# A change to a kernel

A Trainium2 kernel in Tile. Each change is traced through the code before it is run; then its result is given, and at the end why.

## The inputs

From the reference program:

~~~python
D_MODEL = 1024
BATCH = 1
SEQ = 1024
DEPTH = 1
CHUNK = 64
N_META = 16
Q_BLOCK = 128
N_PAD = Q_BLOCK - N_META
PREFIX = N_PAD + N_META
MIX_WIDTH = D_MODEL
RET_HEADS = 4
RET_DV = (MIX_WIDTH // 2) // RET_HEADS
RET_DK = RET_DV // 2
FOX_HEADS = 8
FOX_DH = (MIX_WIDTH // 2) // FOX_HEADS
D_FF = 2816
CONV_W = 3
ROPE_BASE = 10000.0
EPS = 1e-6
NEG = -1e30
RET_QK = RET_HEADS * RET_DK
RET_V = RET_HEADS * RET_DV
FOX_W = FOX_HEADS * FOX_DH
SPLIT_POINTS = (RET_QK, 2 * RET_QK, 2 * RET_QK + RET_V, 2 * RET_QK + 2 * RET_V,
                2 * RET_QK + 2 * RET_V + FOX_W, 2 * RET_QK + 2 * RET_V + 2 * FOX_W,
                2 * RET_QK + 2 * RET_V + 3 * FOX_W)
IN_WIDTH = 2 * RET_QK + 2 * RET_V + 3 * FOX_W + FOX_HEADS
kernel_name = "hymba_retention_fox_convffn_block"
_drawn_inputs = setup_inputs
def setup_inputs(seed: int = 0) -> dict:
    key = jax.random.key(seed)
    ks = jax.random.split(key, 13)
    f32 = jnp.float32
    return {
        "x": jax.random.normal(ks[0], (BATCH, SEQ, D_MODEL), f32),
        "meta_tokens": jax.random.normal(ks[1], (N_META, D_MODEL), f32),
        "attn_norm_g": 1.0 + 0.02 * jax.random.normal(ks[2], (DEPTH, D_MODEL), f32),
        "w_in": jax.random.normal(ks[3], (DEPTH, D_MODEL, IN_WIDTH), f32) * D_MODEL ** -0.5,
        "fox_forget_b": jax.random.uniform(ks[4], (DEPTH, FOX_HEADS), f32, 1.0, 5.0),
        "ret_norm_g": 1.0 + 0.02 * jax.random.normal(ks[5], (DEPTH, RET_V), f32),
        "w_out": jax.random.normal(ks[6], (DEPTH, MIX_WIDTH, D_MODEL), f32) * MIX_WIDTH ** -0.5,
        "ffn_norm_g": 1.0 + 0.02 * jax.random.normal(ks[7], (DEPTH, D_MODEL), f32),
        "w_up": jax.random.normal(ks[8], (DEPTH, D_MODEL, 2 * D_FF), f32) * D_MODEL ** -0.5,
        "conv_w": jax.random.normal(ks[9], (DEPTH, CONV_W, D_FF), f32) * CONV_W ** -0.5,
        "conv_b": 0.02 * jax.random.normal(ks[10], (DEPTH, D_FF), f32),
        "w_down": jax.random.normal(ks[11], (DEPTH, D_FF, D_MODEL), f32) * D_FF ** -0.5,
        "final_norm_g": 1.0 + 0.02 * jax.random.normal(ks[12], (D_MODEL,), f32),
    }
def setup_inputs(seed=0):
    import zlib
    import numpy as np
    out = dict(_drawn_inputs(seed))
    spreads = {}
    factors = {'attn_norm_g': 2.919,
     'ret_norm_g': 6.514,
     'ffn_norm_g': 4.136,
     'conv_b': 6.086,
     'final_norm_g': 2.891}
    for name, (base, spread) in spreads.items():
        noise = np.random.default_rng([zlib.crc32(name.encode()), seed]).standard_normal(out[name].shape)
        drawn = base * np.exp(spread * noise) if base else spread * noise
        out[name] = __import__('jax').numpy.asarray(drawn.astype(out[name].dtype))
    for name, factor in factors.items():
        out[name] = (out[name] * factor).astype(out[name].dtype)
    return out
~~~

## The kernel

This version passes the check below. Parts that the changes do not touch are left out, as marked.

~~~python
from contextlib import ExitStack, nullcontext
import numpy as np
import concourse.bass as bass
import concourse.tile as tile
from concourse import mybir
from concourse.bass import bass_isa
from concourse._compat import with_exitstack
F32 = mybir.dt.float32
F32R = mybir.dt.float32r
AF = mybir.ActivationFunctionType
ALU = mybir.AluOpType
PSUM = bass.MemoryType.PSUM
DRAM = bass.MemoryType.DRAM
P = 128
NM = 16
NF = 1024
NT = NM + NF
Q0 = 14
NQ = NT - Q0
KT = 8
NH_R = 4
NH_F = 8
NFT = 22
EPS = 1e-6
NEG = -1e30
CH_T = [(0, 346), (346, 348), (694, 346)]
CH_Q = [(0, 342), (342, 342), (684, 342)]
TT = [(0, NM)] + [(NM + P * j, P) for j in range(8)]
KTILES = [(P * j, min(P, NT - P * j)) for j in range(9)]
S_AG, S_FG, S_LG, S_RG = 0, 8, 16, 24
S_CW, S_CB, S_FB, S_END = 28, 94, 116, 124
FX = {}
_off = 0
for _p in range(4):
    for _n in ("fv", "fq", "fk"):
        FX[f"{_n}{_p}"] = _off
        _off += KT * P
for _h in range(4):
    FX[f"rg{_h}"] = _off
    _off += KT * P
RVW = [520, 512]
CHUNKS = [(14, 242), (256, 256), (512, 256), (768, 272)]
CW = 272
XG = [0, NM + 256, NM+512, NM+768, NT]
# ... lines 45 to 48 left out
GL = [0, 0, 1, 1]
W1 = [1, 1, 1, 1, 1, 1, 1, 1]
XB = 4
RV = 3
LW = [[max(0, q + n - max(q, P * j)) for j in range(9) if P * j < q + n] for q, n in CHUNKS]
GRP = 2
NATIVE = (2, 3)
NA = 6
NB_ = 0
RB = 2
AHEAD = 1
ND = CHUNKS[3][0] - Q0
GP = 3
WARM = 9
WAB = 2
W0P = 3
NM_ = 2
SCALE = [[], [], [0, 1], [4, 5]]
# ... lines 67 to 73 stand in the diff
@with_exitstack
def tile_hymba_block(ctx, tc, xt, wrv0, wrv1, wft, wout, wup, wdn, small, cst, rope, dtab, out):
    nc = tc.nc
    act, dve, pool, pe, sp = nc.scalar, nc.vector, nc.gpsimd, nc.tensor, nc.sync
    def f(t):
        return t.bitcast(F32)
    def mk(es, name, bufs=1, **kw):
        return es.enter_context(tc.tile_pool(name=name, bufs=bufs, reuse_waits="tile", **kw))
    cp = mk(ctx, "const")
    dr = ctx.enter_context(tc.tile_pool(name="dram", bufs=1, space=DRAM))
    eps_ = ExitStack()
    pj = mk(eps_, "psj", 3, space=PSUM)
    pq = mk(eps_, "psq", 3, space=PSUM)
    pv = mk(eps_, "psv", 2, space=PSUM)
    names = {id(pj): "psj", id(pq): "psq", id(pv): "psv"}
    mix_d = [dr.tile([P, NQ], F32, name=f"mix{k}") for k in range(KT)]
    def bank(pl):
        n = names[id(pl)]
        return pl.tile([P, 512], F32, tag=n, name=n)
    sm = cp.tile([P, S_END], F32, name="sm")
    idf = cp.tile([P, P], F32, name="idf")
# ... lines 95 to 100 stand in the diff
    rT = cp.tile([9, P], F32, name="rT")
    def split(hi, lo, src, eng_lo):
        act.copy(hi, src)
        eng_lo.tensor_tensor(lo, src, f(hi), op=ALU.subtract)
    def rstd(d, n, src, scale, pl):
        pc, fc = (104, 10) if n == NT else (114, 9)
        ps = bank(pl)
        for c in range(fc):
            pe.matmul(ps[:pc, c:c + 1], lhsT=src[:, c::fc], rhs=ones, start=True, stop=True)
        r = cp.tile([P, 10], F32, tag="rst", name="rst", bufs=2)
        act.activation(r[:pc, :fc], ps[:pc, :fc], AF.Sqrt, bias=epsc[:pc], scale=scale)
        dve.reciprocal(r[:pc, :fc], r[:pc, :fc])
        sp.dma_start(d.rearrange("o (p c) -> (o p) c", c=fc), r[:pc, :fc])
    sp_ = mk(ctx, "st", 2)
    wa = ExitStack()
    xp = mk(wa, "xp")
    xh = xp.tile([P, KT, NT], F32R, name="xh")
    xl = xp.tile([P, KT, NT], F32R, name="xl")
    rb = xp.tile([P, NT], F32, name="rb")
    wf = mk(wa, "wf", 2)
    wge = ExitStack()
    wg = mk(wge, "wg", 2)
    def stage(nm, dt=F32):
        return sp_.tile([P, NT], dt, tag="st", name=nm)
    def load_ft(name, eng_lo, after=None):
        off = FX[name]
        hs, ls = [], []
        for half in range(2):
            raw = wf.tile([P, 520], F32, tag="raw", name="f_raw", bufs=RB)[:, :512]
            with tc.issue_after(after.ins) if after is not None else nullcontext():
                sp.dma_start(raw, wft[:, off + half * 512:off + (half + 1) * 512])
            h = wg.tile([P, 4, P], F32R, tag="fh", name="f_hi")
            l = wg.tile([P, 4, P], F32R, tag="fl", name="f_lo")
            split(h, l, raw.rearrange("p (a b) -> p a b", b=P), eng_lo)
            hs.append(h)
            ls.append(l)
        return hs, ls
    def proj_t(unit, chunks, t0):
        hs, ls = unit
        pss = [bank(pj) for _ in chunks]
        for k in range(KT):
            w_h, w_l = hs[k // 4][:, k % 4, :], ls[k // 4][:, k % 4, :]
            for i, (w_, x_) in enumerate(((w_h, xh), (w_h, xl), (w_l, xh))):
                for ps, (a, n) in zip(pss, chunks):
                    pe.matmul(ps[:, :n], lhsT=w_, rhs=x_[:, k, t0 + a:t0 + a + n],
                              start=(k == 0 and i == 0), stop=(k == KT - 1 and i == 2))
        return pss
    def proj_n(wt, k, ps, t0, c0, w):
        w_h, w_l = wt[k]
        x_h, x_l = xh[:, k, t0:t0 + P], xl[:, k, t0:t0 + P]
        pe.matmul(ps[:, :w], lhsT=x_h, rhs=w_h[:, c0:c0 + w], start=(k == 0), stop=False)
        pe.matmul(ps[:, :w], lhsT=x_h, rhs=w_l[:, c0:c0 + w], start=False, stop=False)
        pe.matmul(ps[:, :w], lhsT=x_l, rhs=w_h[:, c0:c0 + w], start=False, stop=(k == KT - 1))
    def load_rv(p, wr, pool_, k):
        w = RVW[p]
        raw = pool_.tile([P, 520], F32, tag="raw", name="rv_raw", bufs=RV)
        sp.dma_start(raw[:, :w], (wrv0, wrv1)[p][:, k * w:(k + 1) * w])
        h = wr.tile([P, 520], F32R, tag="rh", name="rv_hi", bufs=8)
        l = wr.tile([P, 520], F32R, tag="rl", name="rv_lo", bufs=8)
        split(h[:, :w], l[:, :w], raw[:, :w], (dve if RVE == "dve" or (RVE == "mix" and k % 2) else pool) if p == 0 else (dve, pool)[W1[k]])
        return h, l
    def forget_gates(bb, z):
        n = 9 * NH_F
        zf = z.rearrange("p a b -> p (a b)")
        t1, t2, t3, t4 = [bb.tile([P, n], F32, tag=f"fg{i}", name=f"fg{i}") for i in range(4)]
        dve.scalar_tensor_tensor(t1, zf, -1.0, zf, op0=ALU.mult, op1=ALU.max)
        act.activation(t1, t1, AF.Exp, scale=-1.0)
        dve.tensor_scalar(t2, t1, 1.0, None, op0=ALU.add)
        dve.tensor_scalar(t3, t2, -1.0, None, op0=ALU.add)
        dve.tensor_scalar(t4, t3, 0.0, None, op0=ALU.is_equal)
        act.activation(t2, t2, AF.Ln)
        dve.tensor_tensor(t2, t2, t4, op=ALU.add)
        dve.tensor_tensor(t3, t3, t4, op=ALU.add)
        dve.reciprocal(t3, t3)
        dve.tensor_tensor(t1, t1, t3, op=ALU.mult)
        dve.tensor_tensor(t1, t1, t2, op=ALU.mult)
        dve.tensor_scalar(t2, zf, 0.0, None, op0=ALU.min)
        dve.tensor_tensor(t2, t2, t1, op=ALU.subtract)
        tri = bb.tile([P, 2 * P], F32, tag="tri", name="tri")
        sp.dma_start(tri, cst[:, P:3 * P])
        ps = bank(pq)
# ... lines 182 to 184 left out
        cp_ = bb.tile([P, n], F32, tag="fg1", name="cp")
        dve.tensor_scalar(cs, ps[:, :n], -1.0, None, op0=ALU.mult)
        dve.tensor_copy(cp_, ps[:, n:2 * n])
        for j in range(1, 8):
            c = slice(NH_F * j, NH_F * (j + 1))
            dve.tensor_tensor(cp_[:, c], cp_[:, c], cp_[:, NH_F * (j - 1):NH_F * j], op=ALU.add)
        dve.tensor_tensor(cs[:, NH_F:], cs[:, NH_F:], cp_[:, :n - NH_F], op=ALU.subtract)
        pst = bank(pq)
        ct = bb.tile([P, 2 * P], F32, tag="tri", name="ct")
        for i in range(3):
            c_ = bb.tile([P, n], F32R, tag="fg0", name="cpc")
            dve.tensor_copy(c_, cs)
            if i < 2:
                dve.tensor_tensor(cs, cs, f(c_), op=ALU.subtract)
            pe.transpose(pst[:n, :P], f(c_), idf)
            act.copy(ct[:n, :P], pst[:n, :P])
            sp.dma_start(c_d[i:i + 1, :].rearrange("o (r p) -> (o r) p", p=P), ct[:n, :P])
    def retention(p, wt, ps_first):
        rw = RVW[p] - 256
        ots = [gp.tile([P, NQ], F32, tag="g", name="ot") for _ in range(2)]
        dts = []
        for s in range(2):
            dt = bk.tile([P, 514], F32, tag="dt", name="dt", bufs=2)
            sp.dma_start(dt, dtab[2 * p + s])
            dts.append(dt)
        rss = [bb.tile([P, P], F32, tag="rs", name="rs", bufs=2) for _ in range(2)]
        r2s = [None, None]
        if p == 0:
            z = bk.tile([P, 9, NH_F], F32, tag="z", name="z")
            pool.memset(z, 200.0)
        ev = [0]
        for b in range(4):
# ... lines 217 to 219 left out
            qs = Q0 if b == 0 else T0
# ... lines 221 to 223 left out
            for j in js:
# ... lines 225 to 227 left out
                if ps_first is not None and b == 0:
                    ps = ps_first[0][j]
                else:
                    ps = bank(pj)
                    for k in range(KT):
# ... lines 233 to 235 left out
                if p == 0:
                    dve.scalar_tensor_tensor(z[:r, j, :], ps[:r, 256:264], rj[:r, j:j + 1], sm[:r, S_FB:S_FB + 8],
                                             op0=ALU.mult, op1=ALU.add)
# ... lines 239 to 242 left out
                dve.tensor_tensor(t1[:r], y[:r], cw.unsqueeze(2).to_broadcast([r, 4, 2, 32]), op=ALU.mult)
                dve.tensor_tensor(t2[:r, :, 0, :], y[:r, :, 1, :], sw[:, :, 0, :], op=ALU.mult)
                dve.tensor_tensor(t2[:r, :, 1, :], y[:r, :, 0, :], sw[:, :, 1, :], op=ALU.mult)
                dve.tensor_tensor(t1[:r], t1[:r], t2[:r], op=ALU.add)
# ... lines 247 to 272 left out
            for j in js:
# ... lines 274 to 284 left out
                dve.scalar_tensor_tensor(vn[:r, :, 1, :], v3, rj[:r, j:j + 1], f(vn)[:r, :, 0, :],
                                         op0=ALU.mult, op1=ALU.subtract)
            keys = ([(0, qs)] if b == 0 else []) + [(2 * b + 1, T0), (2 * b + 2, T0 + P)]
            for s in range(2):
# ... lines 289 to 293 left out
                for (j, q_) in keys:
                    t0, r = TT[j]
                    n = g1 - q_
                    ps = bank(pq)
# ... lines 298 to 304 left out
                    dve.tensor_tensor(sf[:r, :n], ps[:r, :n], d, op=ALU.mult)
                    split(sh[:r, :n], sl[:r, :n], sf[:r, :n], pool)
                    shs.append(sh)
                    sls.append(sl)
                po = bank(pv)
                first = True
                if b > 0:
                    r2 = r2s[s]
                    pe.matmul(po[:, :nq_], lhsT=r2, rhs=q2[:, :nq_], start=True, stop=False)
                    pe.matmul(po[:, :nq_], lhsT=r2[hs_], rhs=ql[hs_, :nq_], start=False, stop=False)
                    first = False
                for i, (j, q_) in enumerate(keys):
                    r = TT[j][1]
                    n = g1 - q_
                    o_ = po[:, q_ - qs:nq_]
                    pe.matmul(o_, lhsT=vns[j][:r, s, 0, :], rhs=shs[i][:r, :n], start=first, stop=False)
                    pe.matmul(o_, lhsT=vns[j][:r, s, 1, :], rhs=shs[i][:r, :n], start=False, stop=False)
                    pe.matmul(o_, lhsT=vns[j][:r, s, 0, :], rhs=sls[i][:r, :n], start=False, stop=(i == len(keys) - 1))
                    first = False
                act.copy(ots[s][:, qs - Q0:qs - Q0 + nq_], po[:, :nq_])
                if b < 3:
                    pu = bank(pv)
                    for i, j in enumerate(js):
# ... lines 328 to 333 left out
                    act.copy(tmp[hs_], pu[ls_, 0:P])
                    if b == 0:
                        dve.tensor_tensor(R[hs_], pu[hs_, 0:P], tmp[hs_], op=ALU.add)
                    else:
                        g256 = float((1.0 - 2.0 ** (-5 - h)) ** 256)
                        dve.scalar_tensor_tensor(R[hs_], R[hs_], g256, pu[hs_, 0:P], op0=ALU.mult, op1=ALU.add)
                        dve.tensor_tensor(R[hs_], R[hs_], tmp[hs_], op=ALU.add)
                    dve.tensor_tensor(R[hs_], R[hs_], pu[hs_, P:256], op=ALU.add)
                    r2 = bb.tile([P, P], F32R, tag=f"r2{s}", name="r2", bufs=2)
                    act.copy(r2[hs_], R[hs_])
                    dve.tensor_tensor(r2[ls_], R[hs_], f(r2)[hs_], op=ALU.subtract)
# ... lines 345 to 347 left out
        def fin():
            for s in range(2):
                h = 2 * p + s
                sq = bb.tile([P, NQ], F32, tag="rsq", name="rsq")
                act.activation(sq, ots[s], AF.Square)
                if RP[p]:
                    rs_ = bb.tile([P, NQ], F32, tag="rss", name="rss")
                    pool.partition_all_reduce(rs_, sq, P, bass_isa.ReduceOp.add)
                    sp.dma_start(ro_d[h], rs_[0:1, :])
                    r = cp.tile([P, 10], F32, tag="rst", name="rst", bufs=2)
# ... lines 358 to 360 left out
                    dve.reciprocal(r[:114, :9], r[:114, :9])
                    sp.dma_start(ro2, r[:114, :9])
                else:
                    rstd(ro_d[h], NQ, sq, 1.0 / P, pv)
                if p == 1:
                    sp.dma_start(mix_d[h], ots[s])
# ... lines 367 to 369 left out
    eg = ExitStack()
    gp = mk(eg, "gp", 2, side="right")
    ra = ExitStack()
    wr = mk(ra, "wr")
    bk = mk(ra, "bk")
    sp.dma_start(sm, small)
    pool.memset(ones, 1.0)
    pool.memset(epsc, EPS)
    warm = cp.tile([P, 1], F32, name="warm")
    act.activation(warm, ones, AF.Sqrt)
    xs_ = ExitStack()
    xsp = mk(xs_, "xsp", 3)
    acc = stage("acc")
    XW = max(b - a for a, b in zip(XG, XG[1:]))
# ... lines 384 to 387 left out
    for _ in range(WARM):
        pe.matmul(bank(pv), lhsT=zt[:, 0:P], rhs=zt[:, P:], start=True, stop=True)
    pool.memset(r9, 0.0)
    ps_first = ([bank(pj) for _ in range(3)], [bank(pq) for _ in range(3)])
    def load_x(k, gi):
# ... lines 393 to 395 left out
        lx.append(sp.dma_start(xs, xt[:, k * NT + c0:k * NT + c1]))
        if gi == 0:
            wt0.append(load_rv(0, wr, xsp, k))
        g = sm[:, S_AG + k:S_AG + k + 1]
        act.activation(xh[:, k, c0:c1], xs, AF.Copy, scale=g)
        dve.scalar_tensor_tensor(xl[:, k, c0:c1], xs, g, f(xh)[:, k, c0:c1], op0=ALU.mult, op1=ALU.subtract)
        if k == 0:
            act.activation(acc[:, c0:c1], xs, AF.Square)
        else:
            sq = xsp.tile([P, XW], F32, tag="sqx", name="sq", bufs=2)[:, :n]
            if XS[gi] == 0:
                dve.tensor_tensor(sq, xs, xs, op=ALU.mult)
            elif XS[gi] == 1:
                pool.tensor_tensor(sq, xs, xs, op=ALU.mult)
            else:
                act.activation(sq, xs, AF.Square)
            (dve if XAD[gi] == 0 else pool).tensor_tensor(acc[:, c0:c1], acc[:, c0:c1], sq, op=ALU.add)
    def rt_cols(tiles, dst, c0):
        ps = bank(pv)
        for i, (t0, r) in enumerate(tiles):
            m = min(P, NT - t0)
            pe.matmul(ps[:m, i:i + 1], lhsT=acc[:, t0:t0 + m], rhs=ones, start=True, stop=True)
        n = len(tiles)
        parts = [(P, 0, n)] if tiles[-1][0] + P <= NT else [(P, 0, n - 1), (tiles[-1][1], n - 1, n)]
        for m, i, e in parts:
            r_ = dst[:m, c0 + i:c0 + e]
            act.activation(r_, ps[:m, i:e], AF.Sqrt, bias=epsc[:m], scale=1.0 / 1024)
            dve.reciprocal(r_, r_)
    for k in range(KT):
        load_x(k, 0)
        if k == KT - 1:
            rt_cols(TT[:3], rts[0], 0)
        for j in range(3):
            proj_n(wt0, k, ps_first[0][j], TT[j][0], 0, 264)
        for j in range(3):
            proj_n(wt0, k, ps_first[1][j], TT[j][0], 264, 256)
    for gi in range(1, len(rts)):
        for k in range(KT):
            load_x(k, gi)
# ... lines 435 to 440 stand in the diff
            dve.tensor_copy(r9[:, XT[i]:XT[i + 1]], r[:, XT[i]:XT[i + 1]])
        rb_d = dr.tile([1, NT], F32, name="rb_d")
        ps = bank(pv)
        pe.transpose(ps[:9, :P], r9, idf)
        act.copy(rT, ps[:9, :P])
        sp.dma_start(rb_d[:, 0:NM], rT[0:1, 0:NM])
        sp.dma_start(rb_d[:, NM:].rearrange("o (j p) -> (o j) p", p=P), rT[1:9, :])
        sp.dma_start(rb, rb_d.to_broadcast([P, NT]))
    xs_.close()
    bb = mk(ra, "bb")
    fin, ots = retention(0, wt0, ps_first)
    mixg_d = [dr.tile([P, NQ], F32, name=f"mixg{h}") for h in range(7)]
    def gate(h, gt, o, late=False):
        for ps, (a, n) in zip(proj_t(load_ft(f"rg{h}", (dve, pool)[GL[h]], lx[-1] if h == 0 else None), CH_Q, Q0), CH_Q):
            dve.tensor_tensor(gt[:, a:a + n], ps[:, :n], rb[:, Q0 + a:Q0 + a + n], op=ALU.mult)
        act.activation(gt, gt, AF.Silu)
        if late:
            sp.dma_start(o, ro_d[h].to_broadcast([P, NQ]))
            dve.tensor_tensor(gt, gt, o, op=ALU.mult)
            sp.dma_start(o, mix_d[h])
        dve.scalar_tensor_tensor(gt, gt, sm[:, S_RG + h:S_RG + h + 1], o, op0=ALU.mult, op1=ALU.mult)
        sp.dma_start(mixg_d[h] if late else mix_d[h], gt)
    def scale_rows(k):
# ... lines 464 to 470 stand in the diff
    wt1 = [load_rv(1, wr, bb, k) for k in range(KT)]
    gate(1, stage("gate")[:, :NQ], ots[1])
    retention(1, wt1, None)[0]()
    for k in range(2):
        scale_rows(k)
    ra.close()
    wge.close()
    eg.close()
    eps_.close()
    ef = ExitStack()
    pS = mk(ef, "psS", 3, space=PSUM)
    pO, pj = (mk(ef, n, 2, space=PSUM) for n in ("psO", "psD"))
    pT = mk(ef, "psT", 1, space=PSUM)
# ... lines 484 to 498 stand in the diff
        o = 64 - 64 * s
        pool.memset(f(kB[s])[o:o + 32], 1.0)
        pool.memset(f(kB[s])[o + 32:o + 64], 0.0)
# ... lines 502 to 515 stand in the diff
    def w_dma(u):
        if u < len(units_w):
            off = FX[units_w[u]]
            raws[u] = []
            for hf in range(2):
                raw = wf.tile([P, 520], F32, tag="raw", name="f_raw", bufs=RB)[:, :512]
                sp.dma_start(raw, wft[:, off + hf * 512:off + (hf + 1) * 512])
                raws[u].append(raw)
    def w_split(u):
        if u < len(units_w):
            wts[u] = []
            for raw in raws.pop(u):
                h = wg.tile([P, 4, P], F32R, tag="fh", name="f_hi")
                l = wg.tile([P, 4, P], F32R, tag="fl", name="f_lo")
                split(h, l, raw.rearrange("p (a b) -> p a b", b=P), dve)
                wts[u].append((h, l))
    def v_tiles(vst, p, g0):
        js = range(g0, min(9, g0 + 4))
        r = KTILES[g0][1]
        T = bank(pT)
        for j in js:
            pe.transpose(T[:r, (j - g0) * P:(j - g0 + 1) * P], vst[:, P * j:P * j + r], idf)
        src = T[:r, :len(js) * P].rearrange("p (j s e) -> p j s e", s=2, e=64)
        hi, lo = vaH[p % 2][:r, g0:g0 + len(js), 0::2, :], vaL[p % 2][:r, g0:g0 + len(js), 0::2, :]
# ... lines 540 to 552 stand in the diff
            kind, i_ = nm[:2], int(nm[2])
            w_dma(u + 1)
# ... lines 555 to 561 stand in the diff
                st = st[:, :NQ] if kind == "rg" else st
            for ci, (a, n) in enumerate(chunks):
                ps = bank(pj)
                for k in range(KT):
                    w_h, w_l = (t[:, k % 4, :] for t in wts[u][k // 4])
                    for i, (w_, x_) in enumerate(((w_h, xh), (w_h, xl), (w_l, xh))):
                        pe.matmul(ps[:, :n], lhsT=w_, rhs=x_[:, k, t0 + a:t0 + a + n],
                                  start=(k == 0 and i == 0), stop=(k == KT - 1 and i == 2))
                        yield 160
# ... lines 571 to 577 stand in the diff
                else:
                    dve.tensor_tensor(st[:, a:a + n], ps[:, :n], rbs, op=ALU.mult)
                if ci == 0:
                    w_split(u + 1)
# ... lines 582 to 588 stand in the diff
    dup = [None]
    def prep_k(h):
        p, s = divmod(h, 2)
        h_, o_ = HS[s], HS[1 - s]
        prep_c(h)
        act.copy(kB[s][h_], kst[p][h_])
        dve.tensor_tensor(k1[s][o_], kst[p][h_], f(kB[s])[h_], op=ALU.subtract)
        sp.dma_start(f(k1[s])[h_], f(kB[s])[h_])
    def prep_c(h):
        s = h % 2
        o = 64 - 64 * s
        cd = c_d.rearrange("i (j h p) -> i j h p", h=NH_F, p=P)
        sp.dma_start(f(kB[s])[o:o + 3, 0:NM], cd[:, 0, h, 0:NM])
        sp.dma_start(f(kB[s])[o:o + 3, NM:].rearrange("i (j p) -> i j p", p=P), cd[:, 1:9, h, :])
    def prep_q(h):
        p, s = divmod(h, 2)
        h_, o_ = HS[s], HS[1 - s]
        c = slice(Q0, NT)
        act.copy(q1[s][h_, c], qst[p][h_, c])
        sp.dma_start(f(qm[s])[h_, c], f(q1[s])[h_, c])
        dve.tensor_tensor(qB[s][h_, c], qst[p][h_, c], f(q1[s])[h_, c], op=ALU.subtract)
        dup[0] = sp.dma_start(f(q1[s])[o_, c], f(q1[s])[h_, c])
    def max_step(h, j):
        s = h % 2
        t0, R = KTILES[j]
        q_ = Q0 if j == 0 else 0
        w = min(NT, P * j + P)
        for ci, a in enumerate(range(0, w, 512)):
            n = min(512, w - a)
            last = a + n == w
            ps = bank(pS)
            pe.matmul(ps[:R - q_, :n], lhsT=qm[s][:, t0 + q_:t0 + R], rhs=kB[s][:, a:a + n], start=True, stop=not last)
            if last:
                pe.matmul(ps[:R - q_, n - R:n], lhsT=msk[:, q_:R], rhs=idr[:, :R], start=False, stop=True)
            dve.tensor_reduce(mxs[s][:R - q_, j, ci:ci + 1], ps[:R - q_, :n], axis=mybir.AxisListType.X, op=ALU.max)
    def max_end(h):
        s = h % 2
        mf = fp.tile([P, 9], F32, tag="mf", name="mf", bufs=2)
        dve.tensor_reduce(mf, mxs[s], axis=mybir.AxisListType.X, op=ALU.max)
        m2 = fp.tile([P, 2, 9], F32R, tag="m2", name="m2", bufs=2)
        dve.tensor_scalar(m2[:, 0, :], mf, -1.0, None, op0=ALU.mult)
        dve.scalar_tensor_tensor(m2[:, 1, :], mf, -1.0, f(m2)[:, 0, :], op0=ALU.mult, op1=ALU.subtract)
        return m2
    def max_rows(h, m2):
        s = h % 2
        T = bank(pT)
        pe.transpose(T[:18, :P], f(m2).rearrange("p a b -> p (a b)"), idf)
        mr = fp.tile([18, P], F32, tag="mr", name="mr", bufs=2)
        act.copy(mr, T[:18, :P])
        sp.dma_start(md[s].rearrange("i (j p) -> (i j) p", p=P), mr)
        o = 64 - 64 * s + 3
        sp.dma_start(f(qB[s])[o:o + 2, Q0:P], md[s][:, 0:P - Q0])
        dup[0] = sp.dma_start(f(qB[s])[o:o + 2, P:NT], md[s][:, P:NT])
    def head_units(h):
        us = []
        for ci, (qs, qn) in enumerate(CHUNKS):
            cur, w = [], 0
            for i, (t0, r) in enumerate(KTILES):
                if t0 >= qs + qn:
                    break
                q0 = max(qs, t0)
                n = qs + qn - q0
                if w + n > 512:
                    us.append((h, ci, cur))
                    cur, w = [], 0
                cur.append((i, q0, n, w))
                w += n
            us.append((h, ci, cur))
        return us
    units = [u for h in range(NH_F) for u in head_units(h)]
    NU = len(units) // NH_F
    pt, po_ = {}, {}
    def part_s(t):
        h, ci, parts = units[t]
        s = h % 2
        ps = bank(pS)
        pf = fp.tile([P, 512], F32, tag="pf", name="pf", bufs=3)
        P2 = fp.tile([P, 2, 512], F32R, tag="P2", name="P2", bufs=4)
        spans = []
        for (i, q0, n, off) in parts:
            t0, r = KTILES[i]
            diag = q0 < t0 + r
            for e, (k_, q_) in enumerate(((k1, q1), (kB, qB))):
                pe.matmul(ps[:r, off:off + n], lhsT=k_[s][:, t0:t0 + r], rhs=q_[s][:, q0:q0 + n],
                          start=(e == 0), stop=(e == 1 and not diag))
            if diag:
                m = t0 + r - q0
                pe.matmul(ps[:r, off:off + m], lhsT=idr[:, :r], rhs=msk[:, q0 - t0:r], start=False, stop=True)
            if spans and spans[-1][0] == r:
                spans[-1][2] = off + n
            else:
                spans.append([r, off, off + n])
        for r, a, b in spans:
            act.activation(pf[:r, a:b], ps[:r, a:b], AF.Exp)
        for r, a, b in spans:
            act.copy(P2[:r, 0, a:b], pf[:r, a:b])
        pt[t] = (P2, pf, spans)
    def part_d(t):
        P2, pf, spans = pt[t]
        for r, a, b in spans:
            dve.tensor_tensor(P2[:r, 1, a:b], pf[:r, a:b], f(P2)[:r, 0, a:b], op=ALU.subtract)
    o_t = {}
    def part_v(t):
        h, ci, parts = units[t]
        p, s = divmod(h, 2)
        qs, qn = CHUNKS[ci]
        P2 = pt.pop(t)[0]
        last_u = t + 1 == len(units) or units[t + 1][:2] != (h, ci)
        if (h, ci) not in po_:
            po_[h, ci] = bank(pO)
        po = po_[h, ci]
        for x, (i, q0, n, off) in enumerate(parts):
            r = KTILES[i][1]
            vH = vaH[p % 2][:r, i, s:s + 2, :].rearrange("p a b -> p (a b)")
            vL = vaL[p % 2][:r, i, s:s + 2, :].rearrange("p a b -> p (a b)")
            fin = last_u and x == len(parts) - 1
            for e, (v_, P_) in enumerate(((vH, 0), (vH, 1), (vL, 0))):
                pe.matmul(po[:, q0 - qs:qn], lhsT=v_, rhs=P2[:r, P_, off:off + n],
                          start=(i == 0 and e == 0), stop=(fin and e == 2))
# ... lines 708 to 743 stand in the diff
    with tc.manual_schedule(engines=ENG):
        w_dma(0)
        w_split(0)
        run(2 * U + 1)
# ... lines 748 to 764 stand in the diff
                mid = (done[0] + want) // 2
                run(mid)
            elif h == 6 and at == 0:
# ... lines 768 to 780 stand in the diff
                        prep_q(h + 1)
                    if at == 1 and h > 0:
                        prep_k(h + 1)
                    for j in range(9):
                        if SPLIT[j] == at:
                            max_step(h + 1, j)
                    if at == SPLIT[8]:
# ... lines 788 to 837 stand in the diff
    wu = mk(fh, "wu", 3, side="right")
    fw = mk(ctx, "fw")
    rb2 = fw.tile([P, NQ], F32, name="rb2")
    sp.dma_start(rb2, rb2d.to_broadcast([P, NQ]))
    def up(ft):
        hs, ls = [], []
        for half in range(2):
            raw = wu.tile([P, 1024], F32, tag="raw", name="u_raw", bufs=1)
            sp.dma_start(raw, wup[ft, :, half * 1024:(half + 1) * 1024])
            h = wu.tile([P, 4, 2, P], F32R, tag="uh", name="u_hi")
            l = wu.tile([P, 4, 2, P], F32R, tag="ul", name="u_lo")
            split(h.rearrange("p a b c -> p (a b c)"), l.rearrange("p a b c -> p (a b c)"), raw, pool)
            hs.append(h)
            ls.append(l)
        def mm(ab, pss, chunks, t0):
            for k in range(KT):
                wh_, wl_ = hs[k // 4][:, k % 4, ab, :], ls[k // 4][:, k % 4, ab, :]
                for i, (w_, hl) in enumerate(((wh_, 0), (wh_, 1), (wl_, 0))):
                    for ps, (a, n) in zip(pss, chunks):
                        pe.matmul(ps[:, :n], lhsT=w_, rhs=hss[k][:, hl, t0 + a:t0 + a + n],
                                  start=(k == 0 and i == 0), stop=(k == KT - 1 and i == 2))
        pa = [bank(pj) for _ in CH_Q]
        mm(0, pa, CH_Q, 0)
        at = fw.tile([P, NQ], F32, tag="at", name="at")
        for ps, (a, n) in zip(pa, CH_Q):
            dve.tensor_tensor(at[:, a:a + n], ps[:, :n], rb2[:, a:a + n], op=ALU.mult)
        cw = [sm[:, S_CW + 22 * i + ft:S_CW + 22 * i + ft + 1] for i in range(3)]
        ca = fw.tile([P, NF], F32, tag="ca", name="ca")
        act.activation(ca, at[:, 0:NF], AF.Copy, scale=cw[0])
        dve.scalar_tensor_tensor(ca, at[:, 1:1 + NF], cw[1], ca, op0=ALU.mult, op1=ALU.add)
        dve.scalar_tensor_tensor(ca, at[:, 2:2 + NF], cw[2], ca, op0=ALU.mult, op1=ALU.add)
        act.activation(ca, ca, AF.Silu, bias=sm[:, S_CB + ft:S_CB + ft + 1])
        chb = [(0, 512), (512, 512)]
        pb = [bank(pv) for _ in chb]
        mm(1, pb, chb, 2)
        bt = fw.tile([P, NF], F32, tag="bt", name="bt")
        for ps, (a, n) in zip(pb, chb):
            dve.tensor_tensor(bt[:, a:a + n], ps[:, :n], rb2[:, 2 + a:2 + a + n], op=ALU.mult)
        dve.tensor_tensor(bt, bt, ca, op=ALU.mult)
        u = fw.tile([P, 2, NF], F32R, tag="u", name="u", bufs=2)
        act.copy(u[:, 0, :], bt)
        dve.tensor_tensor(u[:, 1, :], bt, f(u)[:, 0, :], op=ALU.subtract)
        wraw = fw.tile([P, 1024], F32, tag="draw", name="d_raw")
        sp.dma_start(wraw, wdn[ft])
        wh = fw.tile([P, 1024], F32R, tag="dh", name="d_hi", bufs=2)
        wl = fw.tile([P, 1024], F32R, tag="dl", name="d_lo", bufs=2)
        split(wh, wl, wraw, pool)
        return u, wh, wl
    def down(sts, c0, n, d):
        ps = bank(pq)
        for i, (u, wh, wl) in enumerate(sts):
            w_h, w_l = wh[:, d * P:(d + 1) * P], wl[:, d * P:(d + 1) * P]
            pe.matmul(ps[:, :n], lhsT=w_h, rhs=u[:, 0, c0:c0 + n], start=(i == 0), stop=False)
            pe.matmul(ps[:, :n], lhsT=w_h, rhs=u[:, 1, c0:c0 + n], start=False, stop=False)
            pe.matmul(ps[:, :n], lhsT=w_l, rhs=u[:, 0, c0:c0 + n], start=False, stop=(i == len(sts) - 1))
        hsl = H[d][:, 2 + c0:2 + c0 + n]
        dve.tensor_tensor(hsl, hsl, ps[:, :n], op=ALU.add)
    prev = []
    for ft in range(NFT):
        prev.append(up(ft))
        if 0 < ft < NFT - 1:
            for d in range(KT):
                for c0 in (0, 512):
                    down(prev[:1], c0, 512, d)
            prev.pop(0)
    fh.close()
    es = mk(ctx, "es", 2, side="right")
# ... lines 905 to 907 left out
    def emit(c0, n, ci, pr):
        if OUTE[ci]:
            prs = es.tile([P, 512], F32, tag="prs", name="prs")[:, :n]
            act.copy(prs, pr)
        m = 512 // n
        for d in range(KT):
# ... lines 914 to 916 left out
            hsl = H[d][:, 2 + c0:2 + c0 + n]
            g = sm[:, S_LG + d:S_LG + d + 1]
            if OUTE[ci] & (1 << d):
                act.activation(ot, hsl, AF.Copy, scale=g)
                pool.tensor_tensor(ot, ot, prs, op=ALU.mult)
            else:
                dve.scalar_tensor_tensor(ot, hsl, g, pr, op0=ALU.mult, op1=ALU.mult)
            if d % m == m - 1:
                sp.dma_start(out[(d + 1 - m) * P:(d + 1) * P, c0:c0 + n].rearrange("(a p) n -> p a n", p=P), o2)
    for ci, (c0, n) in enumerate(FCH):
        ac = es.tile([P, 512], F32, tag="ac", name="ac3")[:, :n]
        for d in range(KT):
            down(prev, c0, n, d)
            hsl = H[d][:, 2 + c0:2 + c0 + n]
            if d == 0:
                act.activation(ac, hsl, AF.Square)
            else:
                sq = es.tile([P, 512], F32, tag="sq4", name="sq4", bufs=4)[:, :n]
                act.activation(sq, hsl, AF.Square)
                last = (pool if SUME[ci] & (1 << d) else dve).tensor_tensor(ac, ac, sq, op=ALU.add)
        ps = bank(pj)
# ... lines 938 to 942 left out
        dve.reciprocal(r, r)
        pr = bank(pv)[:, :n]
        for j in range(m):
            dg = es.tile([P, P], F32, tag="dg", name="dg", bufs=4)
            dve.tensor_scalar(dg, idf, r[:, j:j + 1], None, op0=ALU.mult)
            pe.matmul(pr[:, j * P:(j + 1) * P], lhsT=on, rhs=dg, start=True, stop=True)
        outs.append((c0, n, ci, pr))
        if ci in (0, len(FCH) - 1):
            while outs:
                with tc.issue_after(last.ins):
                    emit(*(outs.pop(0)))
def _tables():
    f64 = np.float64
    inv = (np.float32(1.0) / (np.float32(10000.0) ** (np.arange(32, dtype=np.float32) / np.float32(32)))).astype(np.float32)
    t = np.arange(NT)
# ... lines 958 to 962 left out
    for p in range(2):
# ... lines 964 to 967 left out
        row = np.concatenate([cw.reshape(NT, 128), sw.reshape(NT, 256)], 1)
        for j, (t0, r) in enumerate(TT):
            rope[p, :r, j] = row[t0:t0 + r]
    dtab = np.zeros((NH_R, P, 514), np.float32)
    n = np.arange(P)
    for h in range(NH_R):
# ... lines 974 to 979 left out
        k, q = np.arange(NM)[:, None], np.arange(Q0, Q0 + 258)[None, :]
# ... lines 981 to 986 left out
def _pack(inputs):
    a = {k: np.asarray(v) for k, v in inputs.items()}
    tr = lambda w: w.reshape(-1, P, w.shape[1]).transpose(1, 0, 2)
    xt = tr(np.concatenate([a["meta_tokens"], a["x"][0]], 0).T)
# ... lines 991 to 995 left out
    base = {"rg": 1024, "fq": 1536, "fk": 2048, "fv": 2560}
    wft = np.concatenate([pk(c(base[n[:2]] + 128 * int(n[2]), 128)) for n in FX], 1)
    wo = a["w_out"][0].reshape(8, P, 8, P).transpose(2, 1, 0, 3).reshape(8, P, 1024)
# ... lines 999 to 1001 left out
    sm = np.concatenate([v(a["attn_norm_g"][0]), v(a["ffn_norm_g"][0]), v(a["final_norm_g"]), v(a["ret_norm_g"][0])]
# ... lines 1003 to 1020 left out
~~~

## The check

Each version is built for the chip and then run in the instruction-level simulator with its race detector on. The run must end, and the outputs must be finite and agree with the reference within bounds. A version can fail by a data race, a semaphore race, a deadlock, NaN or inf, wrong values, a read of memory that it has not written, or a refusal by the build. The simulator fills memory that was never written with NaN and refuses most reads of bytes that still belong to an earlier tile. Tile gives a tile its slot at its first write; tiles of one tag take their slots in the order in which the code first writes them, while other ready work may be reordered; a deadlock over slots is found when the kernel is built.

## Change 1, to the kernel above

~~~diff
--- before.py
+++ after.py
@@ -67,7 +67,7 @@
 SC6 = 1
 SCP = 0
 FIN = 1
-RP = [1, 1]
+RP = [1, 0]
 FCH = [(0, 512), (512, 256), (768, 256)]
 SUME = [255, 0, 0]
 OUTE = [127, 8, 66]
@@ -95,6 +95,7 @@
     idr = cp.tile([P, P], F32R, name="idr")
     ones = cp.tile([P, 1], F32, name="ones")
     epsc = cp.tile([P, 1], F32, name="epsc")
+    msk = cp.tile([P, P], F32R, name="msk")
     c_d = dr.tile([3, 9 * NH_F * P], F32, name="c_d")
     rts = [cp.tile([P, 9], F32, name=f"rts{i}") for i in range(len(XG) - 1)]
     r9 = cp.tile([P, 9], F32, name="r9")
@@ -435,6 +436,11 @@
         rt_cols(TT[XT[gi]:XT[gi + 1]], rts[gi], XT[gi])
     sp.dma_start(idf, cst[:, 0:P])
     dve.tensor_copy(idr, idf)
+    mk_ = stage("mk")
+    pool.memset(mk_[:, :P], 0.0)
+    pool.affine_select(mk_[:, :P], mk_[:, :P], pattern=[[1, P]], compare_op=ALU.is_ge, fill=NEG, base=0,
+                       channel_multiplier=-1)
+    dve.tensor_copy(msk, mk_[:, :P])
     ro_d = [dr.tile([1, NQ], F32, name=f"ro{h}") for h in range(4)]
     def norms():
         for i, r in enumerate(rts):
@@ -464,7 +470,7 @@
         raw, rc = stage("sraw")[:, :NQ], stage("src")[:, :NQ]
         sp.dma_start(raw, mix_d[k])
         sp.dma_start(rc, ro_d[k].to_broadcast([P, NQ]))
-        dve.tensor_tensor(raw, raw, rc, op=ALU.mult)
+        pool.tensor_tensor(raw, raw, rc, op=ALU.mult)
         sp.dma_start(mixg_d[k], raw)
     gate(0, stage("gate")[:, :NQ], ots[0])
     fin()
@@ -484,15 +490,11 @@
     names.update({id(pS): "psS", id(pT): "psT", id(pO): "psO", id(pj): "psD"})
     fa = ExitStack()
     fp = mk(fa, "fp", 1, side="right")
+    fqs = ExitStack()
+    fq = mk(fqs, "fq", 1, side="right")
     wg = mk(wa, "wx", 4)
     HS = (slice(0, 64), slice(64, P))
     m7 = []
-    msk = fp.tile([P, P], F32R, name="msk")
-    mk_ = stage("mk")
-    pool.memset(mk_[:, :P], 0.0)
-    pool.affine_select(mk_[:, :P], mk_[:, :P], pattern=[[1, P]], compare_op=ALU.is_ge, fill=NEG, base=0,
-                       channel_multiplier=-1)
-    dve.tensor_copy(msk, mk_[:, :P])
     k1, kB, q1, qB, qm = [[fp.tile([P, NT], F32R, name=f"{n}{s}") for s in range(2)]
                           for n in ("k1", "kB", "q1", "qB", "qm")]
     for s in range(2):
@@ -502,14 +504,15 @@
         for t in (qB[s], qm[s]):
             pool.memset(f(t)[o:o + 64], 0.0)
             sp.dma_start(f(t)[o:o + 3], f(kB[s])[o:o + 3])
-    vaH = [fp.tile([P, 9, 3, 64], F32R, name=f"vaH{i}") for i in range(2)]
-    vaL = [fp.tile([P, 9, 3, 64], F32R, name=f"vaL{i}") for i in range(2)]
+    vaH = [(fq, fp)[i].tile([P, 9, 3, 64], F32R, name=f"vaH{i}") for i in range(2)]
+    vaL = [(fq, fp)[i].tile([P, 9, 3, 64], F32R, name=f"vaL{i}") for i in range(2)]
     for i in range(2):
         pool.memset(f(vaH[i])[:, :, 1, :], 1.0)
         pool.memset(f(vaL[i])[:, :, 1, :], 0.0)
     mxs = [fp.tile([P, 9, 3], F32, name=f"mx{i}") for i in range(2)]
     for t in mxs:
         pool.memset(t, NEG)
+    rs_d = [dr.tile([1, NQ], F32, name=f"rs{i}") for i in range(2)]
     md = [dr.tile([2, 9 * P], F32, name=f"md{i}") for i in range(2)]
     units_w = ["fq0", "fk0", "fv0", "fq1", "fk1", "fv1", "rg2", "fq2", "fk2", "fv2", "rg3", "fq3", "fk3", "fv3"]
     raws, wts, qst, kst = {}, {}, {}, {}
@@ -540,13 +543,16 @@
         act.copy(hi, src)
         dve.tensor_tensor(lo, src, f(hi), op=ALU.subtract)
     def gate_tail(h, gt):
+        o = stage("aux")[:, :NQ]
         act.activation(gt, gt, AF.Silu)
-        o = stage("aux")[:, :NQ]
         sp.dma_start(o, ro_d[h].to_broadcast([P, NQ]))
-        dve.tensor_tensor(gt, gt, o, op=ALU.mult)
-        sp.dma_start(o, mix_d[h])
-        dve.scalar_tensor_tensor(gt, gt, sm[:, S_RG + h:S_RG + h + 1], o, op0=ALU.mult, op1=ALU.mult)
-        sp.dma_start(mixg_d[h], gt)
+        def step1():
+            dve.tensor_tensor(gt, gt, o, op=ALU.mult)
+            sp.dma_start(o, mix_d[h])
+        def step2():
+            dve.scalar_tensor_tensor(gt, gt, sm[:, S_RG + h:S_RG + h + 1], o, op0=ALU.mult, op1=ALU.mult)
+            sp.dma_start(mixg_d[h], gt)
+        return [lambda: None, step1, lambda: None, step2]
     def dense():
         late, c = [], 0
         for u, nm in enumerate(units_w):
@@ -555,7 +561,7 @@
             chunks = CH_Q if kind in ("fq", "rg") else CH_T
             t0 = Q0 if kind in ("fq", "rg") else 0
             if kind in ("fq", "fk"):
-                st = fp.tile([P, NT], F32, tag=kind, name=kind)
+                st = fq.tile([P, NT], F32, tag=kind, name=kind)
                 (qst if kind == "fq" else kst)[i_] = st
             else:
                 st = stage("vst" if kind == "fv" else "gate")
@@ -571,7 +577,6 @@
                         c += 1
                         if c % 12 == 0 and late:
                             late.pop(0)()
-                            yield 400
                 rbs = rb[:, t0 + a:t0 + a + n]
                 if kind == "fq":
                     dve.scalar_tensor_tensor(st[:, t0 + a:t0 + a + n], ps[:, :n], 0.125, rbs, op0=ALU.mult, op1=ALU.mult)
@@ -582,7 +587,7 @@
                 if kind == "fv" and ci > 0:
                     late += [lambda st=st, i_=i_, g=g: v_tiles(st, i_, g) for g in ((0,) if ci == 1 else (4, 8))]
             if kind == "rg":
-                gate_tail(i_, st)
+                late += gate_tail(i_, st)
         for g in late:
             yield 400
             g()
@@ -708,36 +713,85 @@
         if not last_u:
             return
         h_, o_ = HS[s], HS[1 - s]
-        if p not in o_t:
-            o_t[p] = fp.tile([P, NQ], F32, tag="o", name="o", bufs=2)
-        o = o_t[p]
+        if h not in o_t:
+            o_t[h] = fp.tile([P, NQ], F32, tag="o", name="o", bufs=2)
+        o = o_t[h]
         c = slice(qs - Q0, qs - Q0 + qn)
-        dve.reciprocal(o[h_, c], po[o_, :qn])
-        dve.tensor_tensor(o[h_, c], po[h_, :qn], o[h_, c], op=ALU.mult)
-        if p == 3:
+        if h == NH_F - 1:
+            dve.reciprocal(o[h_, c], po[o_, :qn])
+            dve.tensor_tensor(o[h_, c], po[h_, :qn], o[h_, c], op=ALU.mult)
             act.copy(m7[0][h_, c], o[h_, c])
             dve.tensor_tensor(m7[1][h_, c], o[h_, c], f(m7[0])[h_, c], op=ALU.subtract)
-        elif s == 1 and ci == 3:
-            sp.dma_start(mixg_d[4 + p], o)
+            return
+        act.copy(o[:, c], po[:, :qn])
+        if ci == 3:
+            row = 64 - 64 * s
+            sp.dma_start(rs_d[s], o[row:row + 1, :])
+            sr = fp.tile([P, 9], F32, tag="sr", name="sr", bufs=2)
+            sp.dma_start(sr[:114], rs_d[s].rearrange("o (p c) -> (o p) c", c=9))
+            o_t[h] = (o, sr)
+    def norm1(h):
+        s = h % 2
+        o, sr = o_t[h]
+        dve.reciprocal(sr[:114], sr[:114])
+        sp.dma_start(rs_d[s].rearrange("o (p c) -> (o p) c", c=9), sr[:114])
+        rc = stage("rc")[:, :NQ]
+        sp.dma_start(rc[HS[s]], rs_d[s].to_broadcast([64, NQ]))
+        o_t[h] = (o, rc)
+    def norm2(h):
+        p, s = divmod(h, 2)
+        h_ = HS[s]
+        o, rc = o_t.pop(h)
+        dve.tensor_tensor(o[h_], o[h_], rc[h_], op=ALU.mult)
+        if p < 3:
+            sp.dma_start(mixg_d[4 + p][h_, :], o[h_])
+        else:
+            act.copy(m7[0][h_], o[h_])
+            dve.tensor_tensor(m7[1][h_], o[h_], f(m7[0])[h_], op=ALU.subtract)
     def load_m(k, m):
         raw = f(m)[:, 1, :]
         sp.dma_start(raw, mixg_d[k])
-        split(m[:, 0, :], m[:, 1, :], raw, pool)
+        split(m[:, 0, :], m[:, 1, :], raw, dve)
         ms.append((m[:, 0, :], m[:, 1, :]))
+    def load_w(d, pl, w7=None):
+        raw = pl.tile([P, 1024], F32, tag="raw", name="wo_raw", bufs=1)
+        sp.dma_start(raw, wout[d])
+        wh = pl.tile([P, 1024], F32R, tag="uh", name="wo_h", bufs=2)
+        wl = pl.tile([P, 1024], F32R, tag="ul", name="wo_l", bufs=2)
+        split(wh, wl, raw, pool)
+        if w7 is not None:
+            act.copy(w7[:, 0, :], wh[:, NA * P:])
+            act.copy(w7[:, 1, :], wl[:, NA * P:])
+        return wh, wl
+    EARLY = 4
+    w7s, wnext = [], []
+    def fill():
+        for d in range(EARLY):
+            wh, wl = wnext.pop(0)
+            for ci, (a, n) in enumerate(CH_Q):
+                ps = bank(pj)
+                for k in range(NA):
+                    for i, (w_, hl) in enumerate(((wh, 0), (wh, 1), (wl, 0))):
+                        pe.matmul(ps[:, :n], lhsT=w_[:, k * P:(k + 1) * P], rhs=ms[k][hl][:, a:a + n],
+                                  start=(k == 0 and i == 0), stop=(k == NA - 1 and i == 2))
+                        yield 160
+                dve.tensor_tensor(H[d][:, a:a + n], ps[:, :n], H[d][:, a:a + n], op=ALU.add)
+                if ci == 0:
+                    wnext.append(load_w(d + 1, wA, w7s[d + 1] if d + 1 < EARLY else None))
     ms = []
     ENG = {mybir.EngineType.PE, mybir.EngineType.DVE, mybir.EngineType.Activation, mybir.EngineType.Pool}
     LAG = 3
     so = ExitStack()
     dn = dense()
     done = [0]
-    def run(upto):
+    def run(upto, g=None):
         while done[0] < upto:
-            c = next(dn, 0)
+            c = next(dn if g is None else g, 0)
             if c == 0:
                 done[0] = 1 << 60
             done[0] += c
     U = KT * 9 * 160
-    V = U + 1200
+    V = U
     GOAL = [2 * U + V + 5 * U // 8, 4 * U + V + 1, 4 * U + 2 * V + 3 * U // 4, 7 * U + 2 * V + 1, 7 * U + 3 * V + 3 * U // 4,
             10 * U + 3 * V + 1, 1 << 50]
     SPLIT = (3, 4, 4, 5, 5, 6, 7, 8, 9)
@@ -748,17 +802,20 @@
         prep_k(0)
         prep_q(0)
         for j in range(9):
-            run(2 * U + V * (j + 2) // 12)
+            run(2 * U + V * (j + 5) // 15)
             max_step(0, j)
-        run(2 * U + V * 11 // 12)
+        run(2 * U + V * 14 // 15)
         m2 = max_end(0)
         prep_k(1)
         prep_q(1)
         run(2 * U + V + 1)
         max_rows(0, m2)
         run(GOAL[0])
+        fl = None
+        F = EARLY * 9 * NA * 160
         for t in range(len(units) + LAG):
             h, at = divmod(t, NU)
+            want = 0
             if h < 6:
                 want = GOAL[h] + (GOAL[h + 1] - GOAL[h]) * (at + 1) // NU if h < 5 else (
                     GOAL[5] + V * (at + 1) // NU)
@@ -768,13 +825,36 @@
                 run(1 << 50)
                 wa.close()
                 hl_ = mk(ctx, "hl")
-                H = [hl_.tile([P, NQ], F32, name=f"H{d}") for d in range(KT)]
+                H = [hl_.tile([P, NQ], F32, name=f"H{d}") for d in range(EARLY)]
                 ma = mk(so, "ma")
-                m7 += [stage("m7h", F32R)[:, :NQ], stage("m7l", F32R)[:, :NQ]]
+                w7s += [ma.tile([P, 2, (KT - NA) * P], F32R, name=f"w7_{d}") for d in range(EARLY)]
+                mt = [ma.tile([P, 2, NQ], F32R, name=f"m{k}") for k in range(KT)]
+                m7 += [mt[7][:, 0, :], mt[7][:, 1, :]]
+            elif h == 6 and at == 3:
+                fqs.close()
+                wA = mk(fqs, "wA", side="right")
+                wnext.append(load_w(0, wA, w7s[0]))
+                fl = fill()
+                done[0] = 0
+                t0_ = t + 2
+            elif fl is not None:
+                want = F * (t - t0_ + 1) // (len(units) + LAG - t0_)
+                run((done[0] + want) // 2, fl)
+            if h == 6 and at < 5:
+                for k in ((0, 1), (2,), (3,), (4,), (5,))[at]:
+                    load_m(k, mt[k])
+            if h == 6 and 2 <= at < 6:
+                act.dma_start(H[at - 2], xt[:, (at - 2) * NT + Q0:(at - 1) * NT])
+            if h == 6 and at == 12:
+                load_m(6, mt[6])
             if t < len(units):
                 part_s(t)
             if 0 <= t - 1 < len(units):
                 part_d(t - 1)
+            if 0 < h and at == 6:
+                norm1(h - 1)
+            if 0 < h and at == 10:
+                norm2(h - 1)
             if t < len(units):
                 if h < 7:
                     if at == 0 and h > 0:
@@ -788,50 +868,56 @@
                         m2 = max_end(h + 1)
                     if at == SPLIT[8] + 1:
                         max_rows(h + 1, m2)
-            if (h, at) in ((6, 4), (6, 7), (6, 10), (7, 1), (7, 4), (7, 7), (7, 10)):
-                with tc.issue_after(dup[0].ins):
-                    load_m(len(ms), ma.tile([P, 2, NQ], F32R, tag="m", name="m_sp", bufs=7))
-            if h == 6 and at > 4:
-                act.dma_start(H[at - 5], xt[:, (at - 5) * NT + Q0:(at - 4) * NT])
             if h < 6:
                 run(want)
+            elif fl is not None and want:
+                run(want, fl)
             if t - LAG >= 0:
                 part_v(t - LAG)
-    ms.append(m7)
+        run(1 << 50, fl)
+    ms.append((m7[0], m7[1]))
+    w4 = wnext.pop(0)
+    fqs.close()
     fa.close()
     ef.close()
     pj = mk(ctx, "psj", 3, space=PSUM)
     pq = mk(ctx, "psq", 3, space=PSUM)
     pv = mk(ctx, "psv", 2, space=PSUM)
     names.update({id(pj): "psj", id(pq): "psq", id(pv): "psv"})
+    hr_ = mk(ctx, "hr", side="right")
+    H += [hr_.tile([P, NQ], F32, name=f"H{d}") for d in range(EARLY, KT)]
     fh = ExitStack()
     hp = mk(fh, "hp", side="right")
     hss = [hp.tile([P, 2, NQ], F32R, name=f"hs{d}") for d in range(KT)]
     wo = mk(so, "wo")
-    acc2 = wo.tile([P, NQ], F32, name="acc2")
-    for d in range(KT):
-        raw = wo.tile([P, 1024], F32, tag="raw", name="wo_raw", bufs=2)
-        sp.dma_start(raw, wout[d])
-        wh = wo.tile([P, 1024], F32R, tag="uh", name="wo_h", bufs=2)
-        wl = wo.tile([P, 1024], F32R, tag="ul", name="wo_l", bufs=2)
-        split(wh, wl, raw, pool)
-        pss = [bank(pj if d % 2 == 0 else pq) for _ in CH_Q]
-        for k in range(KT):
-            for i, (w_, hl) in enumerate(((wh, 0), (wh, 1), (wl, 0))):
+    acc2 = stage("acc2")[:, :NQ]
+    for di, d in enumerate([d for e in range(EARLY) for d in (EARLY + e, e)]):
+        early = d < EARLY
+        if not early:
+            sp.dma_start(H[d], xt[:, d * NT + Q0:(d + 1) * NT])
+            wh, wl = w4 if d == EARLY else load_w(d, wo)
+        pss = [bank(pj if di % 2 == 0 else pq) for _ in CH_Q]
+        ks = range(NA if early else 0, KT)
+        for k in ks:
+            if early:
+                w_h, w_l = (w7s[d][:, e, (k - NA) * P:(k - NA + 1) * P] for e in range(2))
+            else:
+                w_h, w_l = wh[:, k * P:(k + 1) * P], wl[:, k * P:(k + 1) * P]
+            for i, (w_, hl) in enumerate(((w_h, 0), (w_h, 1), (w_l, 0))):
                 for ps, (a, n) in zip(pss, CH_Q):
-                    pe.matmul(ps[:, :n], lhsT=w_[:, k * P:(k + 1) * P], rhs=ms[k][hl][:, a:a + n],
-                              start=(k == 0 and i == 0), stop=(k == KT - 1 and i == 2))
+                    pe.matmul(ps[:, :n], lhsT=w_, rhs=ms[k][hl][:, a:a + n],
+                              start=(k == ks[0] and i == 0), stop=(k == KT - 1 and i == 2))
         for ps, (a, n) in zip(pss, CH_Q):
             dve.tensor_tensor(H[d][:, a:a + n], ps[:, :n], H[d][:, a:a + n], op=ALU.add)
         g = sm[:, S_FG + d:S_FG + d + 1]
         act.activation(hss[d][:, 0, :], H[d], AF.Copy, scale=g)
         dve.scalar_tensor_tensor(hss[d][:, 1, :], H[d], g, f(hss[d])[:, 0, :], op0=ALU.mult, op1=ALU.subtract)
-        if d == 0:
+        if di == 0:
             act.activation(acc2, H[d], AF.Square)
         else:
-            sq = wo.tile([P, NQ], F32, tag="sq3", name="sq3", bufs=2)
+            sq = wo.tile([P, NQ], F32, tag="sq3", name="sq3", bufs=1)
             act.activation(sq, H[d], AF.Square)
-            (pool if d < 6 else dve).tensor_tensor(acc2, acc2, sq, op=ALU.add)
+            (pool if di < 6 else dve).tensor_tensor(acc2, acc2, sq, op=ALU.add)
     rb2d = dr.tile([1, NQ], F32, name="rb2_d")
     rstd(rb2d, NQ, acc2, 1.0 / 1024, pv)
     so.close()
~~~

### Trace

1. Hunks in order.
- `RP = [1, 0]`: `fin` of `retention(1, ...)` takes the `rstd` branch.
- `msk` moves to `cp`; its fill moves after the `rt_cols` loop, through a `stage("mk")` tile.
- `scale_rows` multiplies on Pool.
- New right-side pool `fq` in `fqs` takes `vaH0`, `vaL0` and tags `fq`, `fk`.
- New DRAM `rs_d`.
- `gate_tail` becomes four deferred steps; `yield 400` goes; `V = U`.
- `part_v` copies numerator and sum to `o`; `norm1`/`norm2` divide later.
- `load_w`, `fill`, pool `wA`, `w7s`, `mt`: rows 0–3 of the output projection begin inside the attention loop.
- After the loop: `w4`, four `H` tiles in `hr`, loop order 4,0,5,1,...

2. `RP`. `rstd(ro_d[h], NQ, sq, 1.0 / P, pv)` uses pc=114, fc=9, and 114·9=1026=NQ. Each column is a single start/stop matmul, so clearing the bank's written bits harms nothing. The same value as the all-reduce path reaches `ro_d`.

3. `msk`. memset, affine_select and copy precede every read. At that point `acc` holds one `st` slot and `mk` the other; both end before later stages need them. Pool in `scale_rows` has SBUF fp32 operands only, which is legal.

4. NU. The chunks give 1, 2, 3 and 7 units (in the last, tiles 0–5 stand alone at 272 columns, then 272+144+16=432). NU=13, 104 units, so `at == 12` exists.

5. Normalisation. For s=0 the lhsT is [v, ones], so the sums are rows 64–127 and row=64; for s=1 it is [ones, v], row=0. `act.copy(o[:, c], po[:, :qn])` reads 128 rows and qn columns, all written by the i=0 matmul with q0=qs. The last unit of head h-1 is handled at at=2 of head h; `norm1` at 6 and `norm2` at 10 follow. `rs_d` goes through sum write, read, reciprocal write and broadcast read on tracked DRAM. `rc[HS[s]]` has 64 partitions, as does `o[h_]`. Head 7 divides directly. Tag `o` has 2 slots: head 7 takes head 5's, whose last use is `norm2(5)` at (6,10).

6. Do three live `st` tiles meet with 2 slots, `gate`, `aux` and `rc`? A unit is 72 matmuls, 11520=U; `late` pops every 12. GOAL in U: 3.625, 5, 6.75, 9, 10.75, 13. `norm1` falls at half of head h's span, `norm2` at 10.5/13.
- h=1: rc 5.875–6.41. `vst1` lives 5.33–6.33, `gate` starts at 6.33 in its slot, `aux` at 7.0 in rc's.
- h=2: rc 7.875–8.57. `step2` pops at 48 matmuls of fq2, 7.667, before rc.
- h=3: rc 9.875–10.41 against `vst2` 9.33–10.33 and `gate` from 10.33; `aux` at 11.
- h=4: rc 11.875, `step2` at 11.667.
- h=5: rc 13.5–13.81 beside `vst3` only.
Never three at once; the closest margin is 0.2U.

7. `fqs.close()` at (6,3). Remaining readers of `fq`: `prep_q(7)` at (6,0), `prep_k(7)` at (6,1), and head 5's last `part_v` at (6,2) on `vaH[0]`. All are emitted before. Head 6 uses `vaH[1]` in `fp`.

8. `fill`. `ms` gains entries 0–5 at at=0..4; the first matmul of `fill` comes at at=5, since want is 0 at at=4. `H[0..3]` load at at=2..5; the first add into H[0] needs 18 matmuls first. Yields: 4·3·18·160=34560=F. At t=106, want=F·24/24. Tag `uh` has 2 slots: the load for d+1 takes the slot of d-1, whose matmuls and `w7` copies are emitted earlier on PE and Act. `raw` has one slot, freed by the earlier Pool split. No cycle. `mixg_d[6]` is complete at (6,10) and loaded at (6,12).

9. Accumulation split. Early rows sum k=0..5 into H, then k=6,7 through `w7s` with `start=(k == ks[0] ...)`, ks[0]=6. The slice `(k - NA) * P` gives 0 and 128 of 256. Rows 4–7 start at k=0. Each row gets all 8 terms once. `m7` rows come from `norm2(6)` and head 7.

10. Space, bytes per partition, padded to 32. Limit about 208 KiB.
- Dense phase left: cp about 3104, st 8320, xp 70720, wf 4160, wx 16384 = 102688. Right: fp 87936 (41600 + 13824 + 256 + 6144 + 16384 + 8256 + small 1472), fq 22144. Sum 212768, just under. The version before differs by about 128 (`sr`), so its passing fits this count. Some lines are left out, so the margin is not certain.
- Fill phase left: 3104+8320+hl 16512+ma 73984=101920; right 87936+wA 20480=108416; sum 210336. Fits.
- Projection: left 101920+wo 24608=126528; right hr 16512+hp 65792=82304; sum 208832. Fits.
- Early phase gains 512 for `msk`; its total cannot be formed from printed lines.

11. `w4 = wnext.pop(0)`, then `fqs.close()`, and then `wh, wl = w4 if d == EARLY`. Does a read after its pool closes touch reused bytes? `wA` covers about 104576–125056 and `wo` 101920–126528, so they overlap, and `wo` tiles (first `sq3` at di=1, then `raw` for d=5) can land on w4. A tile's release depends on all its accessors, and `reuse_waits="tile"` makes the new tile wait for it. The d=4 matmuls need neither `sq3` nor `raw` of d=5, so that wait has no cycle. H[4] lies in `hr`, inside the old `fp` area, and is not read by those matmuls. Whether the builder objects to an access after the close is not decided by the printed lines.

12. Pool nesting. Right side: `fqs` before `fa`, then `hr` in ctx, `fh` closed before `es`. Left: `wo` and `ma` in `so`, above `hl`. The order is last-in first-out. `acc2` as a stage tile takes a free `st` slot after the last `rc`. `bank(pj)` in `fill` runs wholly before `pj` is rebound, because `run(1 << 50, fl)` drains it.

13. Weighing. Slot counts, row choices, accumulation ranges and emission order all hold. The riskiest access is the d=4 matmul reading `w4` after `fqs.close()`; the release over all accessors, with `reuse_waits="tile"`, closes it. The thin space margin is next. The forecast is a pass, with a build refusal as the chief alternative.

Verdict before the run: it passes the check (chance of passing: 75 in 100).

### Result

The version passed the check.

## Why change 1 passed

A near version read memory that it had not written, or went out of bounds:

~~~text
RuntimeError: Attempt to read data for sbuf tensor H0_6128 (id: 792) accessed memory that's potentially conflicting with
  - xh_96 (line 118, id: 18)
~~~

From that version to this one:

~~~diff
--- before.py
+++ after.py
@@ -844,6 +844,6 @@
                 for k in ((0, 1), (2,), (3,), (4,), (5,))[at]:
                     load_m(k, mt[k])
-            if h == 6 and at in (7, 8, 9, 10):
-                act.dma_start(H[at - 7], xt[:, (at - 7) * NT + Q0:(at - 6) * NT])
+            if h == 6 and 2 <= at < 6:
+                act.dma_start(H[at - 2], xt[:, (at - 2) * NT + Q0:(at - 1) * NT])
             if h == 6 and at == 12:
                 load_m(6, mt[6])
~~~

The place most likely to break is the early residual add, `dve.tensor_tensor(H[d][:, a:a + n], ps[:, :n], H[d][:, a:a + n], op=ALU.add)`, which reads `H[d]` while attention still runs. Tile orders conflicting accesses as the code emits them, so the load of x must be emitted before the add.

`fill` is made at unit 81 (h 6, at 3), with `t0_ = t + 2` = 83 and F = 34560 over 24 trips, so 1440 or nine matmuls a trip. The end of at 6 reaches 2880, exactly 18 matmuls, and the generator stands at its 18th yield. At at 7, `run((done[0] + want) // 2, fl)` resumes it and emits the first add into `H[0]`. That line stands above the loads in the same trip.

The near version loaded `H[0]` at at 7, below that run. Its add was therefore the first access to `H0`, whose bytes had been `xh` until `wa.close()`. The message names that pair: `H0_6128` against `xh_96`.

Here `if h == 6 and 2 <= at < 6:` emits all four loads by at 5, and the first add comes at at 7. The refusal of another tile's bytes is the stated check. On a chip (not run) the near order would add onto stale data, and the later load would overwrite the sum.

The trace in hindsight. The forecast was right. Step 8 decided it: loads at at 2 to 5, first `fill` matmul at at 5, 18 matmuls before the first add. It did not place that add at at 7, nor name it the riskiest access; step 13 chose `w4`.

Step 6 is false in "the closest margin is 0.2U". In head 1, `rc` lives to about 6.41U while `vst1` ends and `gate` begins both at 6.33U, a margin of zero; head 3 repeats this at 10.33U. Emission order keeps it sound: `late.pop(0)()` runs inside the matmul loop, before the write to `st`.

The pass settles step 11's doubt about reading `w4` after `fqs.close()`, and step 10's thin margin.

To carry over. When work that adds into a tile is moved into an interleaved generator, count the trip and the place within it where its first add is emitted, and check that the tile's load stands before that point in emission order.
